# A change to a kernel

A Trainium2 kernel in Tile for eight cores. Each change is traced through the code before it is run; then its result is given, and at the end why.

## The inputs

From the reference program:

~~~python
D_MODEL = 1024
BATCH = 1
SEQ = 512
DEPTH = 1
HEAD_DIM = 64
NSA_HEADS = 8
NSA_KV_HEADS = 2
SWA_HEADS = 8
SWA_KV_HEADS = 2
N_HEADS = NSA_HEADS + SWA_HEADS
MIX_WIDTH = N_HEADS * HEAD_DIM
CMP_LEN = 32
CMP_STRIDE = 16
CMP_HIDDEN = 128
SEL_LEN = 64
N_SEL = 16
NSA_WINDOW = 512
NSA_Q_BLOCK = 64
SWA_WINDOW = 128
SWA_Q_BLOCK = 128
D_FF = 2816
CONV_W = 3
PLE_DIM = 256
RMS_EPS = 1e-6
NEG_INF = -1e30
FORCE_BONUS = 1e6
NSA_Q_W = NSA_HEADS * HEAD_DIM
NSA_KV_W = NSA_KV_HEADS * HEAD_DIM
NSA_GATE_W = 3 * NSA_HEADS
SWA_Q_W = SWA_HEADS * HEAD_DIM
SWA_KV_W = SWA_KV_HEADS * HEAD_DIM
IN_SPLITS = [NSA_Q_W] + [NSA_KV_W] * 6 + [NSA_GATE_W, SWA_Q_W, SWA_KV_W, SWA_KV_W]
IN_WIDTH = sum(IN_SPLITS)
IN_SPLIT_POINTS = [int(v) for v in np.cumsum(IN_SPLITS)[:-1]]
kernel_name = 'hybrid_nsa_swa_sink_convffn_block'
_drawn_inputs = setup_float32
def setup_float32(seed: int = 0) -> dict:
    key = jax.random.key(0)
    ks = jax.random.split(key, 24)
    f32 = jnp.float32
    L = DEPTH
    def nrm(k, shape, scale):
        return jax.random.normal(k, shape, f32) * scale
    def gain(k):
        return 1.0 + 0.02 * jax.random.normal(k, (L, D_MODEL), f32)
    return {
        'x': nrm(ks[0], (BATCH, SEQ, D_MODEL), 1.0),
        'p': nrm(ks[1], (DEPTH, BATCH, SEQ, PLE_DIM), 1.0),
        'attn_pre_g': gain(ks[2]),
        'w_in': nrm(ks[3], (L, D_MODEL, IN_WIDTH), D_MODEL ** -0.5),
        'cmp_pe_k': nrm(ks[4], (L, CMP_LEN, HEAD_DIM), 0.02),
        'cmp_w1_k': nrm(ks[5], (L, CMP_LEN * HEAD_DIM, CMP_HIDDEN), (CMP_LEN * HEAD_DIM) ** -0.5),
        'cmp_w2_k': nrm(ks[6], (L, CMP_HIDDEN, HEAD_DIM), CMP_HIDDEN ** -0.5),
        'cmp_pe_v': nrm(ks[7], (L, CMP_LEN, HEAD_DIM), 0.02),
        'cmp_w1_v': nrm(ks[8], (L, CMP_LEN * HEAD_DIM, CMP_HIDDEN), (CMP_LEN * HEAD_DIM) ** -0.5),
        'cmp_w2_v': nrm(ks[9], (L, CMP_HIDDEN, HEAD_DIM), CMP_HIDDEN ** -0.5),
        'sinks': nrm(ks[10], (L, SWA_HEADS), 1.0),
        'w_o': nrm(ks[11], (L, MIX_WIDTH, D_MODEL), MIX_WIDTH ** -0.5),
        'attn_post_g': gain(ks[12]),
        'mlp_pre_g': gain(ks[13]),
        'w_gate_up': nrm(ks[14], (L, D_MODEL, 2 * D_FF), D_MODEL ** -0.5),
        'conv_w': nrm(ks[15], (L, CONV_W, D_FF), CONV_W ** -0.5),
        'conv_b': nrm(ks[16], (L, D_FF), 0.01),
        'w_down': nrm(ks[17], (L, D_FF, D_MODEL), D_FF ** -0.5),
        'mlp_post_g': gain(ks[18]),
        'w_ple': nrm(ks[19], (L, PLE_DIM, D_MODEL), PLE_DIM ** -0.5),
        'w_ple_gate': nrm(ks[20], (L, D_MODEL, D_MODEL), D_MODEL ** -0.5),
    }
def setup_float32(seed=0):
    import zlib
    import numpy as np
    out = dict(_drawn_inputs(seed))
    spreads = {}
    factors = {'cmp_pe_k': 8.0,
     'cmp_pe_v': 6.058,
     'attn_post_g': 3.629,
     'mlp_pre_g': 3.42,
     'conv_b': 23.411,
     'mlp_post_g': 18.652}
    for name, (base, spread) in spreads.items():
        noise = np.random.default_rng([zlib.crc32(name.encode()), seed]).standard_normal(out[name].shape)
        drawn = base * np.exp(spread * noise) if base else spread * noise
        out[name] = __import__('jax').numpy.asarray(drawn.astype(out[name].dtype))
    for name, factor in factors.items():
        out[name] = (out[name] * factor).astype(out[name].dtype)
    return out
def setup_inputs():
    return {k: jnp.asarray(v).astype(jnp.bfloat16) for k, v in setup_float32(0).items()}
~~~

## The kernel

This version passes the check below.

~~~python
import numpy as np
import concourse.bass as bass
from concourse import mybir
from concourse.libnrt import PhysicalAddress, get_dma_mask_from_physical, logical_to_physical_core_id
from concourse.kernels.custom_comms.subchip_allgather import plan
from concourse.kernels.custom_comms.operand import DstId, remote_transfer
BF = mybir.dt.bfloat16
F32 = mybir.dt.float32
ACT = mybir.ActivationFunctionType
ALU = mybir.AluOpType
AX = mybir.AxisListType
G8 = [list(range(8))]
EPS = 1e-6
NEG = -1e30
def input_shard_spec():
    return {}
def _slopes():
    s = np.exp2(-8.0 * (np.arange(16, dtype=np.float64) + 1.0) / 16)
    return np.stack([s[8:], s[:8]], axis=1).astype(np.float32)
def kernel(tc, ins, outs):
    nc = tc.nc
    out = outs[0]
    R = nc.partition_id()
    g64 = (R // 4) * 64
    q4 = R % 4
    q2 = (R // 2) % 2
    slopes_d = nc.inline_tensor(_slopes(), name="slopes")
    x = ins["x"][0]
    w_in = ins["w_in"][0].rearrange("(c p) f -> p c f", p=128)
    with tc.sbuf_pool(name="const", bufs=1) as cp, \
         tc.sbuf_pool(name="work", bufs=2) as wp, \
         tc.psum_pool(name="ps", bufs=1) as pp:
        def sb(shape, dt, name, tag=None):
            return cp.tile(shape, dt, name=name, tag=tag or name)
        def mmps(name="mm"):
            return pp.tile([128, 512], F32, tag="mm", name=name, bufs=4)
        def tpps(name="tp"):
            return pp.tile([128, 1024], BF, tag="mm", name=name, bufs=4)
        def ops(name="o"):
            return pp.tile([128, 512], F32, tag="o", name=name, bufs=4)
        E = mybir.EngineType
        order = tc.manual_schedule(engines={E.PE, E.Activation, E.DVE, E.SP, E.Pool})
        order.__enter__()
        def gate(dma, ins):
            tc.add_manual_dep(dma.ins, ins.ins.name,
                              mybir.DependencyInfo(mybir.DependencyClass.Sync, mybir.DependencyReason.DATA), reason="load gate")
        epst = sb([128, 1], F32, "epst")
        nc.vector.memset(epst[:], EPS)
        dmy = sb([128, 1], F32, "dmy")
        def preload(func):
            nc.scalar.activation(dmy[:], epst[:], func)
        idb = sb([128, 128], BF, "idb")
        nc.gpsimd.memset(idb[:], 0.0)
        nc.gpsimd.affine_select(idb[:], idb[:], pattern=[[-1, 128]], base=0, channel_multiplier=1,
                                compare_op=ALU.not_equal, fill=1.0)
        idf = sb([128, 128], F32, "idf")
        nc.vector.tensor_copy(idf[:], idb[:])
        onesb = sb([128, 128], BF, "onesb")
        nc.vector.memset(onesb[:], 1.0)
        sel = sb([128, 16], BF, "sel")
        nc.gpsimd.tensor_copy(sel[:], idb[:, bass.ds(R * 16, 16)])
        stage = sb([24, 128], BF, "stage")
        preload(ACT.Sqrt)
        xn = sb([128, 4, 1024], BF, "xn", "xnhall")
        nc.sync.dma_start(out=xn[:, 0, :], in_=x[0:128, :])
        stg0 = sb([8, 128], BF, "stg0")
        nc.scalar.dma_start(out=stg0[:], in_=ins["attn_pre_g"][0].rearrange("(c p) -> c p", p=128))
        for i, nm in enumerate(["attn_post_g", "mlp_pre_g", "mlp_post_g"]):
            nc.gpsimd.dma_start(out=stage[i * 8:(i + 1) * 8, :], in_=ins[nm][0].rearrange("(c p) -> c p", p=128))
        for i in range(1, 4):
            nc.sync.dma_start(out=xn[:, i, :], in_=x[i * 128:(i + 1) * 128, :])
        wkv = sb([128, 8, 128], BF, "wkv")
        nc.sync.dma_start(out=wkv[:, :, 0:64], in_=w_in[:, :, bass.ds(1024 + 128 * q4 - 512 * q2 + g64, 64)])
        nc.sync.dma_start(out=wkv[:, :, 64:128], in_=w_in[:, :, bass.ds(512 + 128 * q4 + 1048 * q2 + g64, 64)])
        wq = sb([128, 8, 128], BF, "wq")
        nc.sync.dma_start(out=wq[:, :, 0:64], in_=w_in[:, :, bass.ds(R * 64, 64)])
        nc.sync.dma_start(out=wq[:, :, 64:128], in_=w_in[:, :, bass.ds(1304 + R * 64, 64)])
        wgt = sb([128, 8, 3], BF, "wgt")
        nc.sync.dma_start(out=wgt[:], in_=w_in[:, :, bass.ds(1280 + R * 3, 3)])
        w1 = sb([128, 2, 32, 128], BF, "w1", "w1fall")
        w1d = [ins[nm][0].rearrange("(l d) h -> d l h", d=64) for nm in ("cmp_w1_k", "cmp_w1_v")]
        nc.sync.dma_start(out=w1[64:128, 0], in_=w1d[0])
        w2 = sb([128, 2, 64], BF, "w2")
        nc.sync.dma_start(out=w2[:, 0, :], in_=ins["cmp_w2_k"][0])
        nc.sync.dma_start(out=w2[:, 1, :], in_=ins["cmp_w2_v"][0])
        cvs = sb([4, 352], BF, "cvs")
        nc.sync.dma_start(out=cvs[0:3, :], in_=ins["conv_w"][0, :, bass.ds(R * 352, 352)])
        nc.sync.dma_start(out=cvs[3:4, :], in_=ins["conv_b"][0:1, bass.ds(R * 352, 352)])
        pes = sb([32, 128], BF, "pes")
        nc.gpsimd.dma_start(out=pes[:, 0:64], in_=ins["cmp_pe_k"][0])
        nc.gpsimd.dma_start(out=pes[:, 64:128], in_=ins["cmp_pe_v"][0])
        slp = sb([128, 2], F32, "slp")
        nc.gpsimd.dma_start(out=slp[:], in_=slopes_d[bass.ds(R, 1), :].to_broadcast([128, 2]))
        cst = sb([128, 1], BF, "cst")
        nc.gpsimd.dma_start(out=cst[:], in_=ins["sinks"][0:1, bass.ds(R, 1)].to_broadcast([128, 1]))
        pn = sb([128, 4, 256], BF, "pn")
        wo = sb([128, 8, 1024], BF, "wo")
        wg = sb([128, 8, 704], BF, "wg")
        wgd = ins["w_gate_up"][0].rearrange("(c p) f -> p c f", p=128)
        wd = sb([128, 3, 1024], BF, "wd")
        wpl = sb([128, 2, 1024], BF, "wpl")
        kio = sb([128, 512], F32, "kio", "kmg")
        nc.gpsimd.iota(kio[:], pattern=[[1, 512]], base=-384, channel_multiplier=0, allow_small_or_imprecise_dtypes=True)
        pio = sb([128, 4], F32, "pio")
        nc.gpsimd.iota(pio[:], pattern=[[-128, 4]], base=0, channel_multiplier=1, allow_small_or_imprecise_dtypes=True)
        cio = sb([128, 4, 31], F32, "cio")
        nc.gpsimd.iota(cio[:], pattern=[[0, 4], [16, 31]], base=31, channel_multiplier=0, allow_small_or_imprecise_dtypes=True)
        mD = sb([128, 128], BF, "mD")
        nc.gpsimd.memset(mD[:], 0.0)
        nc.gpsimd.affine_select(mD[:], mD[:], pattern=[[1, 128]], base=0, channel_multiplier=-1, compare_op=ALU.is_ge, fill=NEG)
        mS = sb([128, 128], BF, "mS")
        nc.gpsimd.memset(mS[:], 0.0)
        nc.gpsimd.affine_select(mS[:], mS[:], pattern=[[-1, 128]], base=-1, channel_multiplier=1, compare_op=ALU.is_ge, fill=NEG)
        vld = sb([128, 4], F32, "vld")
        nc.gpsimd.memset(vld[:], 1.0)
        nc.gpsimd.affine_select(vld[:], vld[:], pattern=[[128, 4]], base=-31, channel_multiplier=1, compare_op=ALU.is_ge, fill=0.0)
        def warm(n):
            f = ops("warm")
            for _ in range(n):
                nc.tensor.matmul(f[:], lhsT=idb[:], rhs=idb[:].unsqueeze(1).to_broadcast([128, 4, 128]), start=True, stop=True)
        def fill(n, f):
            for _ in range(n):
                nc.tensor.matmul(f[:], lhsT=idb[:], rhs=idb[:].unsqueeze(1).to_broadcast([128, 4, 128]), start=True, stop=True)
        xt = sb([128, 8, 512], BF, "xt")
        ss = sb([128, 4], F32, "ss")
        ms = sb([128, 4], F32, "ms")
        rr = sb([128, 4], F32, "rr")
        gn = sb([128, 32], F32, "gn")
        junk = wp.tile([128, 1024], BF, name="junk", bufs=1)
        warm(4)
        gpb = tpps("gpb")
        nc.tensor.transpose(gpb[:, 0:8], stg0[:], idb[0:8, 0:8])
        nc.vector.tensor_copy(gn[:, 0:8], gpb[:, 0:8])
        for i in range(4):
            tp = tpps()
            tq = tpps("tq") if i == 3 else tp
            for c in range(8):
                nc.tensor.transpose((tq if c > 5 else tp)[:, c * 128:(c + 1) * 128], xn[:, i, c * 128:(c + 1) * 128], idb[:])
            nc.scalar.activation(junk[:], xn[:, i, :], ACT.Square, accum_out=ss[:, i:i + 1])
            src = tp[:].rearrange("p (c t) -> p c t", c=8)
            if i == 3:
                nc.scalar.activation(ms[:], ss[:], ACT.Sqrt, scale=1.0 / 1024, bias=epst[:])
                nc.vector.reciprocal(rr[:], ms[:])
            nd = 6 if i == 3 else 8
            nc.vector.tensor_tensor(xt[:, 0:nd, i * 128:(i + 1) * 128], src[:, 0:nd], gn[:, 0:nd].unsqueeze(2).to_broadcast([128, nd, 128]), op=ALU.mult)
            for c in range(nd, 8):
                nc.scalar.activation(xt[:, c, i * 128:(i + 1) * 128], tq[:, c * 128:(c + 1) * 128], ACT.Copy, scale=gn[:, c:c + 1])
        def proj(w):
            ps = mmps("prj")
            for c in range(8):
                nc.tensor.matmul(ps[:], lhsT=w[:, c, :], rhs=xt[:, c, :], start=(c == 0), stop=(c == 7))
            return ps
        kvg = sb([128, 4, 544], BF, "kvg")
        og = sb([64, 8, 128], BF, "og")
        hall = [sb([128, 8, 256], BF, f"hall{h}") for h in range(2)]
        rb2 = sb([128, 8, 64], F32, "rb2")
        YP = ((0, 1), (2, 3), (4, 5), (6,), (7,))
        ytmp = [sb([128, 8, len(cc_), 64], BF, f"ytmp{p}") for p, cc_ in enumerate(YP)]
        block = tc.collective(replica_groups=G8, shared_outs=[kvg[:, :, 0:512], og[:], hall[0][:], hall[1][:], rb2[:]] + [t[:] for t in ytmp], sems=10)
        cc = block.__enter__()
        sems = cc.sems
        kvps = ops("kvps")
        rps = ops("rps")
        gtp = ops("gtp")
        def gates(tiles):
            for i in tiles:
                for c in range(8):
                    nc.tensor.matmul(gtp[:, i * 3:(i + 1) * 3], lhsT=xt[:, c, i * 128:(i + 1) * 128], rhs=wgt[:, c, :],
                                     start=(c == 0), stop=(c == 7))
        for i in range(4):
            if i == 2:
                for t in range(4):
                    nc.tensor.matmul(rps[:, t * 128:(t + 1) * 128], lhsT=rr[:, t:t + 1].to_broadcast([128, 128]), rhs=idf[:], start=True, stop=True)
            for c in range(8):
                nc.tensor.matmul(kvps[:, i * 128:(i + 1) * 128], lhsT=wkv[:, c, :], rhs=xt[:, c, i * 128:(i + 1) * 128], start=(c == 0), stop=(c == 7))
        rbc = sb([128, 512], F32, "rbc")
        nc.scalar.copy(rbc[:], rps[:])
        preload(ACT.Exp)
        kv = sb([128, 512], BF, "kv")
        nc.vector.tensor_tensor(kv[:], kvps[:], rbc[:], op=ALU.mult)
        sem = sems[0]
        for arm in tc.SwitchCoreId([mybir.EngineType.Pool], n=256):
            me = plan(4, arm.node_id_4 & 1)[arm.pa.phys]
            for w in [me.writes[me.rank ^ k] for k in (2, 3, 1, 0)]:
                pa = PhysicalAddress.from_phys(w.dst)
                cc.remote_dma_fused([remote_transfer(dst_ids=[DstId(rid=pa.rid, pnc=pa.pnc)], dma_engine_mask=0xffff,
                                                     remote_sem=sem.sem, src=kv[:], dst=kvg[:, me.rank, 0:512])])
        cc.wait_inc(sem, 64, acquire=[kvg[:, :, 0:512]])
        tN = sb([128, 512], F32, "tN", "tng")
        nc.vector.tensor_scalar(tN[:], kio[:], slp[:, 0:1], None, op0=ALU.mult)
        nc.gpsimd.affine_select(tN[:], tN[:], pattern=[[-1, 512]], base=384, channel_multiplier=1, compare_op=ALU.is_ge, fill=NEG)
        tS = sb([128, 256], F32, "tS")
        nc.vector.tensor_scalar(tS[:], kio[:, 256:512], slp[:, 1:2], None, op0=ALU.mult)
        nc.gpsimd.affine_select(tS[:], tS[:], pattern=[[-1, 256]], base=128, channel_multiplier=1, compare_op=ALU.is_ge, fill=NEG)
        nc.gpsimd.affine_select(tS[:], tS[:], pattern=[[1, 256]], base=-1, channel_multiplier=-1, compare_op=ALU.is_ge, fill=NEG)
        tC = sb([128, 4, 31], F32, "tC")
        nc.vector.tensor_scalar(tC[:], cio[:], slp[:, 0:1], None, op0=ALU.mult)
        nc.gpsimd.affine_select(tC[:], tC[:], pattern=[[128, 4], [-16, 31]], base=-31, channel_multiplier=1, compare_op=ALU.is_ge, fill=NEG)
        bN = sb([128, 4], F32, "bN")
        nc.vector.tensor_scalar(bN[:], pio[:], slp[:, 0:1], None, op0=ALU.mult)
        bS = sb([128, 2], F32, "bS")
        nc.vector.tensor_scalar(bS[:], pio[:, 0:2], slp[:, 1:2], None, op0=ALU.mult)
        skq = sb([128, 2], F32, "skq")
        nc.vector.tensor_tensor(skq[:, 0:1], bS[:, 0:1], cst[:], op=ALU.add)
        g_ = nc.vector.tensor_scalar(skq[:, 1:2], skq[:, 0:1], -1.0, None, op0=ALU.mult)
        gate(nc.sync.dma_start(out=w1[64:128, 1], in_=w1d[1]), g_)
        nc.sync.dma_start(out=wo[0:64], in_=ins["w_o"][0, 0:512].rearrange("(r d) f -> d r f", d=64))
        nc.sync.dma_start(out=wo[64:128], in_=ins["w_o"][0, 512:1024].rearrange("(r d) f -> d r f", d=64))
        nc.sync.dma_start(out=pn[:], in_=ins["p"][0, 0].rearrange("(t p) d -> p t d", t=4))
        qT = sb([128, 512], BF, "qT")
        pep = tpps("pep")
        nc.tensor.transpose(pep[64:128, 0:32], pes[:, 0:64], idb[0:32, 0:32])
        nc.tensor.transpose(pep[64:128, 32:64], pes[:, 64:128], idb[0:32, 0:32])
        nc.vector.tensor_copy(kvg[64:128, 0:2, 512:544], pep[64:128, 0:64].rearrange("p (j l) -> p j l", j=2))
        ps = proj(wq)
        nc.vector.scalar_tensor_tensor(qT[:], ps[:], 0.125, rbc[:], op0=ALU.mult, op1=ALU.mult)
        gates(range(4))
        gt = sb([128, 4, 3], F32, "gt")
        nc.vector.tensor_tensor(gt[:], gtp[:, 0:12].rearrange("p (t j) -> p t j", t=4), rr[:].unsqueeze(2).to_broadcast([128, 4, 3]), op=ALU.mult)
        nc.scalar.activation(gt[:], gt[:], ACT.Tanh, scale=0.5)
        nc.gpsimd.tensor_scalar(gt[:], gt[:], 0.5, 0.5, op0=ALU.mult, op1=ALU.add)
        nc.gpsimd.tensor_tensor(gt[:, :, 0], gt[:, :, 0], vld[:], op=ALU.mult)
        nmf = sb([128, 4, 4], F32, "nmf")
        nmb = sb([128, 4, 4], BF, "nmb")
        jb = wp.tile([128, 512], BF, name="jb", bufs=1)
        vn = sb([128, 4, 3, 65], BF, "vn")
        nc.gpsimd.memset(vn[:, :, :, 64:65], 1.0)
        vc = sb([31, 65], BF, "vc")
        nc.gpsimd.memset(vc[:, 64:65], 1.0)
        ab = []
        for k in range(3):
            a = sb([128, 520], BF, f"a{k}")
            nc.gpsimd.memset(a[:, 0:8], 0.0)
            ab.append(a)
        QK = {1: (qT[0:64], kvg[0:64, 2]), 2: (qT[0:64], kvg[0:64, 0]), 3: (qT[64:128], kvg[64:128, 2])}
        def s_mm(ty, tiles, bank):
            q, k = QK[ty]
            off, res = 0, {}
            for i in tiles:
                j0 = 0 if ty < 3 else max(i - 1, 0)
                n = (i + 1 - j0) * 128
                nc.tensor.matmul(bank[:, off:off + n], lhsT=q[:, i * 128:(i + 1) * 128], rhs=k[:, j0 * 128:j0 * 128 + n], start=True, stop=True)
                res[i] = (bank, off, n)
                off += n
            return res
        def s_max(ty, i, where):
            bank, off, n = where
            tab = tN[:, 512 - n:512] if ty < 3 else tS[:, 256 - n:256]
            nc.vector.tensor_tensor_reduce(jb[:, 0:n], bank[:, off:off + n], tab, scale=-1.0, scalar=3e38 if ty < 3 else skq[:, 1:2],
                                           op0=ALU.add, op1=ALU.min, accum_out=nmf[:, ty, i:i + 1])
            if i == 3:
                nc.vector.tensor_copy(nmb[:, ty, :], nmf[:, ty, :])
        PT = {}
        class pass2:
            def __init__(self, ty, ds):
                self.ty, self.ds = ty, ds
                self.st = mmps("st")
                self.n, self.pos = 0, {}
                for d in ds:
                    self.pos[d] = self.n
                    self.n += 4 - d
            def scores(self):
                q, k = QK[self.ty]
                return [lambda c=(self.pos[d] + j) * 128, j=j, d=d: nc.tensor.matmul(
                            self.st[:, c:c + 128], lhsT=k[:, j * 128:(j + 1) * 128], rhs=q[:, (j + d) * 128:(j + d + 1) * 128],
                            start=(c == 0), stop=False) for d in self.ds for j in range(4 - d)]
            def cut(self):
                for d in self.ds:
                    msk = mD if d == 0 else (mS if self.ty == 3 else None)
                    if msk is not None:
                        nc.tensor.matmul(self.st[:, self.pos[d] * 128:(self.pos[d] + 4 - d) * 128], lhsT=idb[:],
                                         rhs=msk[:].unsqueeze(1).to_broadcast([128, 4 - d, 128]), start=False, stop=False)
            def shift(self):
                for d in self.ds:
                    for j in range(4 - d):
                        c = (self.pos[d] + j) * 128
                        nc.tensor.matmul(self.st[:, c:c + 128], lhsT=nmb[:, self.ty, j + d:j + d + 1].to_broadcast([128, 128]), rhs=idb[:],
                                         start=False, stop=(c == (self.n - 1) * 128))
            def expo(self):
                for d in self.ds:
                    n = (4 - d) * 128
                    pt = sb([128, 512], BF, f"pt{self.ty}{d}")
                    nc.scalar.activation(pt[:, 0:n], self.st[:, self.pos[d] * 128:self.pos[d] * 128 + n], ACT.Exp,
                                         bias=(bN if self.ty < 3 else bS)[:, d:d + 1])
                    PT[self.ty, d] = pt
        def zipped(*lists):
            for _, _, f in sorted((i / len(l), n, f) for n, l in enumerate(lists) for i, f in enumerate(l)):
                f()
        hid = [sb([128, 31], F32, f"hid{j}") for j in range(2)]
        hsq = [sb([128, 31], F32, f"hsq{j}") for j in range(2)]
        hb = [sb([128, 31], BF, f"hb{j}") for j in range(2)]
        hbias = sb([128, 2], F32, "hbias")
        def comp_hid(hp, j):
            src = kvg[64:128, j].rearrange("p (n l) -> p n l", l=16)
            return [lambda l=l: nc.tensor.matmul(hp[:, 0:33], lhsT=w1[64:128, j, l, :],
                                                 rhs=src[:, 0:33, l] if l < 16 else src[:, 1:34, l - 16],
                                                 start=(l == 0), stop=(l == 31)) for l in range(32)]
        def comp_in(hp, j):
            nc.scalar.copy(hbias[:, j:j + 1], hp[:, 32:33])
            nc.scalar.activation(hsq[j][:], hp[:, 0:31], ACT.Square, bias=hbias[:, j:j + 1])
            nc.scalar.activation(hid[j][:], hp[:, 0:31], ACT.Identity, bias=hbias[:, j:j + 1])
            nc.gpsimd.tensor_scalar(hsq[j][:], hsq[j][:], 0.044715, 1.0, op0=ALU.mult, op1=ALU.add)
            nc.gpsimd.tensor_tensor(hsq[j][:], hsq[j][:], hid[j][:], op=ALU.mult)
        def comp_out(j):
            nc.scalar.activation(hsq[j][:], hsq[j][:], ACT.Tanh, scale=0.7978845608028654)
            nc.gpsimd.tensor_scalar(hsq[j][:], hsq[j][:], 1.0, None, op0=ALU.add)
            nc.gpsimd.tensor_tensor(hb[j][:], hsq[j][:], hid[j][:], op=ALU.mult)
        def pv(ty, o, i):
            sl, vi = {1: (1, 0), 2: (2, 1), 3: (3, 2)}[ty]
            dd = range(i + 1) if ty < 3 else range(2 if i else 1)
            for d in dd:
                nc.tensor.matmul(o[:, i * 65:(i + 1) * 65], lhsT=PT[ty, d][:, (i - d) * 128:(i - d + 1) * 128],
                                 rhs=vn[:, i - d, vi, :], start=(d == 0), stop=(d == dd[-1]))
        def v4(o):
            return o[:, 0:260].rearrange("p (t e) -> p t e", t=4)
        onat = sb([128, 4, 128], BF, "onat")
        W = sb([128, 3, 4], F32, "W")
        acc = sb([128, 4, 64], F32, "acc")
        acc2 = sb([128, 4, 64], F32, "acc2")
        def weigh(ty, o, dst):
            nc.vector.reciprocal(W[:, ty, :], v4(o)[:, :, 64])
            nc.vector.tensor_tensor(W[:, ty, :], W[:, ty, :], gt[:, :, ty], op=ALU.mult)
            nc.vector.tensor_tensor(dst[:], v4(o)[:, :, 0:64], W[:, ty, :].unsqueeze(2).to_broadcast([128, 4, 64]), op=ALU.mult)
        warm(2)
        bA, bB, bC = mmps("s"), mmps("s"), mmps("s")
        xA, xB = ops("sx"), ops("sx")
        vtp = pp.tile([128, 1024], BF, tag="o", name="vtp", bufs=4)
        hp0 = ops("hp0")
        S1 = s_mm(1, (0, 2), bA)
        S3 = s_mm(3, (0, 1), xA)
        S1.update(s_mm(1, (1,), bB))
        S3.update(s_mm(3, (2, 3), xB))
        S1.update(s_mm(1, (3,), bC))
        for i in (0, 2, 1, 3):
            s_max(1, i, S1[i])
        zipped(comp_hid(hp0, 0))
        comp_in(hp0, 0)
        for i in range(4):
            nc.tensor.transpose(vtp[:, i * 128:(i + 1) * 128], kvg[:, 3, i * 128:(i + 1) * 128], idb[:])
        for i in range(4):
            nc.tensor.transpose(vtp[:, 512 + i * 64:512 + (i + 1) * 64], kvg[0:64, 1, i * 128:(i + 1) * 128], idb[0:64, 0:64])
        nc.scalar.copy(vn[:, :, 0::2, 0:64], vtp[:, 0:512].rearrange("p (t j d) -> p t j d", t=4, j=2))
        comp_out(0)
        for i in range(4):
            s_max(3, i, S3[i])
        st10 = pass2(1, (0,))
        zipped(st10.scores())
        st10.cut()
        b1, b0 = mmps("s"), mmps("s")
        S2 = s_mm(2, (1,), b1)
        fill(1, b0)
        S2.update(s_mm(2, (0, 2), b0))
        st10.shift()
        st10.expo()
        st11 = pass2(1, (1,))
        S2.update(s_mm(2, (3,), ops("s")))
        hp1 = ops("hp1")
        zipped(st11.scores())
        for i in (1, 0, 2, 3):
            s_max(2, i, S2[i])
        st11.shift()
        st11.expo()
        nc.tensor.matmul(hp0[0:64, 64:95], lhsT=w2[:, 0, :], rhs=hb[0][:], start=True, stop=True)
        kcT = sb([64, 31], BF, "kcT")
        nc.scalar.activation(kcT[:], hp0[0:64, 64:95], ACT.Copy, scale=0.5)
        st12 = pass2(1, (2, 3))
        st30 = pass2(3, (0,))
        zipped(st30.scores(), st12.scores())
        st12.shift()
        st30.cut()
        st30.shift()
        st12.expo()
        for i in range(4):
            nc.tensor.matmul(hp0[:, 192 + i * 31:192 + (i + 1) * 31], lhsT=qT[0:64, i * 128:(i + 1) * 128], rhs=kcT[:], start=True, stop=True)
        csf = sb([128, 4, 31], F32, "csf")
        nc.scalar.copy(csf[:].rearrange("p t n -> p (t n)"), hp0[:, 192:316])
        st30.expo()
        nc.gpsimd.tensor_tensor(csf[:], csf[:], tC[:], op=ALU.add)
        nc.vector.tensor_reduce(nmf[:, 0, :], csf[:], axis=AX.X, op=ALU.max)
        nc.gpsimd.tensor_tensor(csf[:], csf[:], nmf[:, 0, :].unsqueeze(2).to_broadcast([128, 4, 31]), op=ALU.subtract)
        st31 = pass2(3, (1,))
        st20 = pass2(2, (0,))
        st21 = pass2(2, (1,))
        st22 = pass2(2, (2, 3))
        zipped(st31.scores(), st20.scores())
        st31.cut()
        st31.shift()
        st31.expo()
        zipped(comp_hid(hp1, 1), st21.scores() + st22.scores())
        st20.cut()
        nc.vector.tensor_copy(hbias[:, 1:2], hp1[:, 32:33])
        nc.vector.tensor_scalar(hid[1][:], hp1[:, 0:31], hbias[:, 1:2], None, op0=ALU.add)
        nc.vector.tensor_tensor(hsq[1][:], hid[1][:], hid[1][:], op=ALU.mult)
        nc.vector.tensor_scalar(hsq[1][:], hsq[1][:], 0.044715, 1.0, op0=ALU.mult, op1=ALU.add)
        nc.vector.tensor_tensor(hsq[1][:], hsq[1][:], hid[1][:], op=ALU.mult)
        nc.scalar.copy(vn[:, :, 1, 0:64], vtp[:, 512:768].rearrange("p (t d) -> p t d", t=4))
        for t in (st20, st21, st22):
            t.shift()
            t.expo()
            if t is st20:
                nc.scalar.activation(hsq[1][:], hsq[1][:], ACT.Tanh, scale=0.7978845608028654)
                cpb = sb([128, 4, 31], BF, "cpb")
                nc.scalar.activation(cpb[:], csf[:], ACT.Exp)
                esk = sb([128, 4], F32, "esk")
                nc.scalar.activation(esk[:], nmb[:, 3, :], ACT.Exp, bias=skq[:, 0:1])
        oS = ops("oS")
        for i in range(4):
            pv(1, oS, i)
        nc.vector.scalar_tensor_tensor(hb[1][:], hsq[1][:], 1.0, hid[1][:], op0=ALU.add, op1=ALU.mult)
        weigh(1, oS, acc)
        oX = ops("oX")
        for i in range(4):
            pv(3, oX, i)
        nc.tensor.matmul(hp1[0:31, 128:192], lhsT=hb[1][:], rhs=w2[:, 1, :], start=True, stop=True)
        nc.vector.tensor_scalar(vc[:, 0:64], hp1[0:31, 128:192], 0.5, None, op0=ALU.mult)
        ctp = pp.tile([128, 1024], BF, tag="o", name="ctp", bufs=4)
        for i in range(4):
            nc.tensor.transpose(ctp[0:31, i * 128:(i + 1) * 128], cpb[:, i, :], idb[:])
        cpt = sb([31, 512], BF, "cpt")
        nc.scalar.copy(cpt[:], ctp[0:31, 0:512])
        nc.vector.tensor_tensor(esk[:], esk[:], v4(oX)[:, :, 64], op=ALU.add)
        nc.vector.reciprocal(esk[:], esk[:])
        for i in range(4):
            nc.scalar.activation(onat[:, i, 64:128], oX[:, i * 65:i * 65 + 64], ACT.Copy, scale=esk[:, i:i + 1])
        oC = ops("oC")
        for i in range(4):
            nc.tensor.matmul(oC[:, i * 65:(i + 1) * 65], lhsT=cpt[:, i * 128:(i + 1) * 128], rhs=vc[:], start=True, stop=True)
        weigh(0, oC, acc2)
        nc.gpsimd.tensor_tensor(acc[:], acc[:], acc2[:], op=ALU.add)
        oW = ops("oW")
        for i in range(4):
            pv(2, oW, i)
        nc.vector.reciprocal(W[:, 2, :], v4(oW)[:, :, 64])
        nc.vector.tensor_tensor(W[:, 2, :], W[:, 2, :], gt[:, :, 2], op=ALU.mult)
        for i in range(4):
            nc.vector.scalar_tensor_tensor(onat[:, i, 0:64], oW[:, i * 65:i * 65 + 64], W[:, 2, i:i + 1], acc[:, i, :], op0=ALU.mult, op1=ALU.add)
        own = mmps("own")
        ow = own[:].rearrange("p (c a t) -> p c a t", c=8, t=4)
        for c in range(8):
            for t in range(4):
                nc.tensor.matmul(ow[:, c, :, t], lhsT=xn[:, t, c * 128:(c + 1) * 128], rhs=sel[:], start=True, stop=True)
        ownp = mmps("ownp")
        ow = ownp[:, 0:128].rearrange("p (c a t) -> p c a t", c=2, t=4)
        for c in range(2):
            for t in range(4):
                nc.tensor.matmul(ow[:, c, :, t], lhsT=pn[:, t, c * 128:(c + 1) * 128], rhs=sel[:], start=True, stop=True)
        misc = tpps("misc")
        nc.tensor.transpose(misc[:, 0:24], stage[:], idb[0:24, 0:24])
        for k in range(3):
            n = 128 if k < 2 else 96
            nc.tensor.transpose(misc[0:n, 32 + 4 * k:36 + 4 * k], cvs[:, k * 128:k * 128 + n], idb[0:4, 0:4])
        cv = sb([128, 3, 4], F32, "cv")
        nc.scalar.copy(gn[:, 8:32], misc[:, 0:24])
        nc.scalar.copy(cv[:, 0:2].rearrange("p k j -> p (k j)"), misc[:, 32:40])
        nc.scalar.copy(cv[0:96, 2], misc[0:96, 40:44])
        xo = sb([128, 512], BF, "xo")
        nc.scalar.copy(xo[:], own[:])
        pT = sb([128, 2, 64], BF, "pT")
        nc.scalar.copy(pT[:].rearrange("p c t -> p (c t)"), ownp[:, 0:128])
        sem = sems[1]
        inc = cc.remote_dma_broadcast_einops(og[:], onat[:], remote_sem=sem, rearrange="R (S a) t c -> S (a t) R c")
        cc.wait_inc(sem, inc, acquire=[og[:]])
        preload(ACT.Sqrt)
        def bc(r, n=8):
            return r[:].unsqueeze(1).to_broadcast([128, n, 64])
        def v3(t):
            return t.rearrange("p (c t) -> p c t", t=64)
        def gb(lo, n=8):
            return gn[:, lo:lo + n].unsqueeze(2).to_broadcast([128, n, 64])
        GG = sb([128, 8], F32, "GG")
        nc.gpsimd.tensor_tensor(GG[:], gn[:, 8:16], gn[:, 16:24], op=ALU.mult)
        xoG = sb([128, 512], F32, "xoG", "tng")
        nc.gpsimd.tensor_tensor(v3(xoG[:]), v3(xo[:]), gb(16), op=ALU.mult)
        warm(1)
        otp = tpps("otp")
        for r in range(8):
            t_og = nc.tensor.transpose(otp[:, r * 64:(r + 1) * 64], og[:, r, :], idb[0:64, 0:64])
        d = nc.sync.dma_start(out=wg[:, :, 0:352], in_=wgd[:, :, bass.ds(R * 352, 352)])
        gate(d, t_og)
        nc.sync.dma_start(out=wg[:, :, 352:704], in_=wgd[:, :, bass.ds(2816 + R * 352, 352)])
        oT = sb([128, 8, 64], BF, "oT")
        nc.vector.tensor_copy(oT[:].rearrange("p r t -> p (r t)"), otp[:, 0:512])
        HS = (slice(0, 256), slice(256, 512))
        def tokmm(ps, w, rhs, nk):
            for c in range(8):
                for k in range(nk):
                    nc.tensor.matmul(ps[:, c * 64:(c + 1) * 64], lhsT=w[:, k, c * 128:(c + 1) * 128], rhs=rhs[:, k, :],
                                     start=(k == 0), stop=(k == nk - 1))
        def inv_rms(srcs, name, mid=None):
            sq = wp.tile([128, 512], BF, name="sq")
            sp = ops("sp")
            for h in range(2):
                nc.scalar.activation(sq[:, HS[h]], srcs[h], ACT.Square)
                for c in range(4 * h, 4 * h + 4):
                    nc.tensor.matmul(sp[:, 0:64], lhsT=onesb[:], rhs=sq[:, c * 64:(c + 1) * 64], start=(c == 0), stop=(c == 7))
            if mid:
                mid()
            m = sb([128, 64], F32, name + "m")
            nc.scalar.activation(m[:], sp[:, 0:64], ACT.Sqrt, scale=1.0 / 1024, bias=epst[:])
            r = sb([128, 64], F32, name)
            nc.vector.reciprocal(r[:], m[:])
            return r
        mx = [mmps(f"mx{h}") for h in range(2)]
        for c in range(8):
            for k in range(8):
                nc.tensor.matmul(mx[c // 4][:, (c % 4) * 64:(c % 4 + 1) * 64], lhsT=wo[:, k, c * 128:(c + 1) * 128], rhs=oT[:, k, :],
                                 start=(k == 0), stop=(k == 7))
        wpg = sb([128, 8, 1024], BF, "wpg", "wo")
        mgg = sb([128, 512], F32, "mgg", "kmg")
        def mk_mgg():
            for h in range(2):
                nc.vector.tensor_tensor(v3(mgg[:, HS[h]]), v3(mx[h][:, 0:256]), GG[:, 4 * h:4 * h + 4].unsqueeze(2).to_broadcast([128, 4, 64]), op=ALU.mult)
        r1 = inv_rms([mx[0][:, 0:256], mx[1][:, 0:256]], "r1", mk_mgg)
        x1 = sb([128, 512], F32, "x1")
        h2 = sb([128, 512], BF, "h2")
        warm(18)
        for h in range(2):
            nc.vector.tensor_tensor(v3(mgg[:, HS[h]]), v3(mgg[:, HS[h]]), bc(r1, 4), op=ALU.mult)
            nc.vector.tensor_tensor(h2[:, HS[h]], mgg[:, HS[h]], xoG[:, HS[h]], op=ALU.add)
            inc = cc.remote_dma_broadcast_einops(hall[h][:], h2[:, HS[h]], remote_sem=sems[2 + h], repeat="R p f -> S p R f")
        for h in range(2):
            nc.vector.tensor_tensor(v3(x1[:, HS[h]]), v3(mx[h][:, 0:256]), gb(8 + 4 * h, 4), op=ALU.mult)
        nc.vector.tensor_tensor(v3(x1[:]), v3(x1[:]), bc(r1), op=ALU.mult)
        nc.vector.tensor_tensor(x1[:], x1[:], xo[:], op=ALU.add)
        r2 = inv_rms([x1[:, HS[0]], x1[:, HS[1]]], "r2")
        preload(ACT.Gelu_apprx_tanh)
        inc2 = cc.remote_dma_broadcast_einops(rb2[:], r2[:], remote_sem=sems[4], repeat="R p f -> S p R f")
        cc.wait_inc(sems[2], inc, acquire=[hall[0][:]])
        cc.wait_inc(sems[3], inc, acquire=[hall[1][:]])
        cc.wait_inc(sems[4], inc2, acquire=[rb2[:]])
        rb2f = rb2[:].rearrange("p r t -> p (r t)")
        hv = [t[:].rearrange("p r (c t) -> p r c t", c=4) for t in hall]
        def gu(ps, col, m, cs):
            for c in cs:
                t = nc.tensor.matmul(ps[0:m, :], lhsT=wg[:, c, col:col + m], rhs=hv[c // 4][:, :, c % 4, :], start=(c == 0), stop=(c == 7))
            return t
        NF = (128, 128, 96)
        gk = []
        ges = []
        for k in range(3):
            n = NF[k]
            a = ab[k]
            gk.append(mmps(f"g{k}"))
            t_gu = gu(gk[k], k * 128, n, range(8))
            if k == 0:
                d = nc.sync.dma_start(out=wd[:, 0:2], in_=ins["w_down"][0, bass.ds(R * 352, 256)].rearrange("(k p) d -> p k d", p=128))
                gate(d, t_gu)
                nc.sync.dma_start(out=wd[0:96, 2], in_=ins["w_down"][0, bass.ds(R * 352 + 256, 96)])
                nc.sync.dma_start(out=wpl[:], in_=ins["w_ple"][0].rearrange("(c p) f -> p c f", p=128))
                for kk in range(2):
                    nc.sync.dma_start(out=wpg[:, 4 * kk:4 * kk + 4], in_=ins["w_ple_gate"][0, kk * 512:(kk + 1) * 512].rearrange("(c p) f -> p c f", p=128))
            nc.vector.tensor_tensor(a[0:n, 8:520], gk[k][0:n, :], rb2f[0:n, :], op=ALU.mult)
            src = a[0:n, 8 + 504:8 + 512].rearrange("p (s t) -> p s t", t=4)[:, :, 0:3]
            dst = a[0:n, 0:8].rearrange("p (s t) -> p s t", t=4)[:, :, 1:4]
            nc.vector.tensor_copy(dst, src)
            y = wp.tile([128, 512], F32, name="y")
            nc.scalar.activation(y[0:n], a[0:n, 8:520], ACT.Identity, scale=cv[0:n, k, 2:3], bias=cv[0:n, k, 3:4])
            nc.vector.scalar_tensor_tensor(y[0:n], a[0:n, 4:516], cv[0:n, k, 1:2], y[0:n], op0=ALU.mult, op1=ALU.add)
            nc.vector.scalar_tensor_tensor(y[0:n], a[0:n, 0:512], cv[0:n, k, 0:1], y[0:n], op0=ALU.mult, op1=ALU.add)
            ge = wp.tile([128, 512], F32, name="ge", bufs=3)
            nc.scalar.activation(ge[0:n], y[0:n], ACT.Gelu_apprx_tanh)
            nc.gpsimd.tensor_tensor(ge[0:n], ge[0:n], rb2f[0:n, :], op=ALU.mult)
            ges.append(ge)
        aas = []
        for k in range(3):
            n = NF[k]
            pu = mmps(f"u{k}")
            gu(pu, 352 + k * 128, n, range(8))
            aa = sb([128, 512], BF, f"aa{k}")
            nc.vector.tensor_tensor(aa[0:n], pu[0:n, :], ges[k][0:n], op=ALU.mult)
            aas.append(aa)
        ych = [ops(f"y{c}") for c in range(3)] + [mmps(f"y{c}") for c in range(3, 6)]
        yb = sb([128, 8, 512], BF, "yb", "xnhall")
        def down(c, k):
            n = 128 if k < 2 else 96
            nc.tensor.matmul(ych[c][:], lhsT=wd[0:n, k, c * 128:(c + 1) * 128], rhs=aas[k][0:n, :], start=(k == 0), stop=(k == 2))
        for k in range(2):
            for c in range(6):
                down(c, k)
        for c in range(8):
            if c >= 6:
                ych.append(mmps(f"y{c}"))
                down(c, 0)
                down(c, 1)
            down(c, 2)
            if c == 7:
                nc.vector.tensor_copy(yb[:, c, 0:256], ych[c][:, 0:256])
                nc.scalar.copy(yb[:, c, 256:512], ych[c][:, 256:512])
            elif c % 2:
                nc.vector.tensor_copy(yb[:, c, :], ych[c][:])
            else:
                nc.scalar.copy(yb[:, c, :], ych[c][:])
            for p, cs_ in enumerate(YP):
                if cs_[-1] == c:
                    inc = cc.remote_dma_broadcast_einops(ytmp[p][:], yb[:, cs_[0]:c + 1, :], remote_sem=sems[5 + p], rearrange="R p c (S q) -> S p R c q")
        for p in range(5):
            cc.wait_inc(sems[5 + p], inc, acquire=[ytmp[p][:]])
        block.__exit__(None, None, None)
        preload(ACT.Sqrt)
        ep = ops("ep")
        tokmm(ep, wpl, pT, 2)
        eh = sb([128, 512], F32, "eh")
        nc.vector.tensor_scalar(eh[:], ep[:], 0.5, None, op0=ALU.mult)
        yp = [mmps(f"yp{h}") for h in range(2)]
        for p, cs_ in enumerate(YP):
            o = (cs_[0] % 4) * 64
            for r in range(8):
                nc.tensor.matmul(yp[cs_[0] // 4][:, o:o + 64 * len(cs_)], lhsT=idb[:], rhs=ytmp[p][:, r].rearrange("p c t -> p (c t)"),
                                 start=(cs_[0] % 4 == 0 and r == 0), stop=(cs_[-1] % 4 == 3 and r == 7))
        yg = sb([128, 512], F32, "yg")
        def mk_yg():
            for h in range(2):
                nc.vector.tensor_tensor(v3(yg[:, HS[h]]), v3(yp[h][:, 0:256]), gb(24 + 4 * h, 4), op=ALU.mult)
        r3 = inv_rms([yp[0][:, 0:256], yp[1][:, 0:256]], "r3", mk_yg)
        preload(ACT.Tanh)
        x2b = sb([128, 512], BF, "x2b")
        x2 = sb([128, 512], F32, "x2")
        warm(4)
        for h in range(2):
            nc.vector.tensor_tensor(v3(yg[:, HS[h]]), v3(yg[:, HS[h]]), bc(r3, 4), op=ALU.mult)
            nc.vector.tensor_tensor(x2b[:, HS[h]], yg[:, HS[h]], x1[:, HS[h]], op=ALU.add)
        nc.gpsimd.tensor_tensor(x2[:], yg[:], x1[:], op=ALU.add)
        gp = [mmps(f"gp{h}") for h in range(2)]
        def gpm(h, k0):
            for k in range(k0, k0 + 4):
                for c in range(4):
                    nc.tensor.matmul(gp[h][:, c * 64:(c + 1) * 64], lhsT=wpg[:, k, (4 * h + c) * 128:(4 * h + c + 1) * 128],
                                     rhs=x2b[:, k * 64:(k + 1) * 64], start=(k == 0 and c == 0), stop=(k == 7 and c == 3))
        gpm(0, 0)
        gpm(1, 0)
        gpm(0, 4)
        gpm(1, 4)
        th = sb([128, 512], F32, "th")
        ob = sb([128, 512], BF, "ob")
        fo = sb([128, 512], BF, "fo")
        od = out[0].rearrange("(t r a) (h f) -> h a t r f", t=4, r=8, h=2)
        with tc.collective(replica_groups=G8, shared_outs=[yb[:]], sems=2) as cc:
            sems = cc.sems
            for h in range(2):
                nc.scalar.activation(th[:, HS[h]], gp[h][:, 0:256], ACT.Tanh, scale=0.5)
            for h in range(2):
                s = HS[h]
                P = slice(h * 64, h * 64 + 64)
                nc.vector.scalar_tensor_tensor(th[:, s], th[:, s], 1.0, eh[:, s], op0=ALU.add, op1=ALU.mult)
                nc.vector.tensor_tensor(ob[:, s], th[:, s], x2[:, s], op=ALU.add)
                fps = tpps("fps")
                for c in range(4):
                    nc.tensor.transpose(fps[P, c * 128:(c + 1) * 128], ob[:, h * 256 + c * 64:h * 256 + (c + 1) * 64], idb[:])
                nc.scalar.copy(fo[P, :], fps[P, 0:512])
                for arm in tc.SwitchCoreId([mybir.EngineType.Pool], n=256):
                    r = arm.logical % 8
                    dst = logical_to_physical_core_id(arm.logical - r, arm.node_id_4 & 1, trn_type="TRN2")
                    mask = get_dma_mask_from_physical(arm.pa.phys, dst)
                    pa = PhysicalAddress.from_phys(dst)
                    cc.remote_dma_fused([remote_transfer(dst_ids=[DstId(rid=pa.rid, pnc=pa.pnc)], dma_engine_mask=mask,
                                                         remote_sem=sems[h].sem, src=fo[P, :], dst=yb[P, r, :])])
                    if h == 1 and r == 0:
                        for g in range(2):
                            cc.wait_inc(sems[g], 4 * 16 + 4 * 8, acquire=[yb[g * 64:g * 64 + 64]])
        od = out[0].rearrange("(t r a) (h f) -> h a t r f", t=4, r=8, h=2)
        for h in range(2):
            for t in range(4):
                (nc.sync if t % 2 else nc.scalar).dma_start(out=od[h, :, t], in_=yb[h * 64 + t:h * 64 + 64:4])
        order.__exit__(None, None, None)
~~~

## The check

Each version is built for the chip and then run in the instruction-level simulator with its race detector on. The run must end, and the outputs must be finite and agree with the reference within bounds. A version can fail by a data race, a semaphore race, a deadlock, NaN or inf, wrong values, a read of memory that it has not written, or a refusal by the build. The simulator fills memory that was never written with NaN and refuses most reads of bytes that still belong to an earlier tile. Tile gives a tile its slot at its first write; tiles of one tag take their slots in the order in which the code first writes them, while other ready work may be reordered; a deadlock over slots is found when the kernel is built.

## Change 1, to the kernel above

~~~diff
--- before.py
+++ after.py
@@ -571,6 +571,7 @@
             aas.append(aa)
         ych = [ops(f"y{c}") for c in range(3)] + [mmps(f"y{c}") for c in range(3, 6)]
         yb = sb([128, 8, 512], BF, "yb", "xnhall")
+        res = [t[:].rearrange("p r f -> p (r f)").rearrange("p (t f) -> p t f", t=4) for t in hall]
         def down(c, k):
             n = 128 if k < 2 else 96
             nc.tensor.matmul(ych[c][:], lhsT=wd[0:n, k, c * 128:(c + 1) * 128], rhs=aas[k][0:n, :], start=(k == 0), stop=(k == 2))
@@ -633,8 +634,7 @@
         th = sb([128, 512], F32, "th")
         ob = sb([128, 512], BF, "ob")
         fo = sb([128, 512], BF, "fo")
-        od = out[0].rearrange("(t r a) (h f) -> h a t r f", t=4, r=8, h=2)
-        with tc.collective(replica_groups=G8, shared_outs=[yb[:]], sems=2) as cc:
+        with tc.collective(replica_groups=G8, shared_outs=[hall[0][:], hall[1][:]], sems=2) as cc:
             sems = cc.sems
             for h in range(2):
                 nc.scalar.activation(th[:, HS[h]], gp[h][:, 0:256], ACT.Tanh, scale=0.5)
@@ -642,7 +642,8 @@
                 s = HS[h]
                 P = slice(h * 64, h * 64 + 64)
                 nc.vector.scalar_tensor_tensor(th[:, s], th[:, s], 1.0, eh[:, s], op0=ALU.add, op1=ALU.mult)
-                nc.vector.tensor_tensor(ob[:, s], th[:, s], x2[:, s], op=ALU.add)
+                nc.vector.tensor_tensor(ob[:, s].rearrange("p (c t a) -> p c a t", c=4, t=4), th[:, s].rearrange("p (c a t) -> p c a t", c=4, t=4),
+                                        x2[:, s].rearrange("p (c a t) -> p c a t", c=4, t=4), op=ALU.add)
                 fps = tpps("fps")
                 for c in range(4):
                     nc.tensor.transpose(fps[P, c * 128:(c + 1) * 128], ob[:, h * 256 + c * 64:h * 256 + (c + 1) * 64], idb[:])
@@ -652,13 +653,14 @@
                     dst = logical_to_physical_core_id(arm.logical - r, arm.node_id_4 & 1, trn_type="TRN2")
                     mask = get_dma_mask_from_physical(arm.pa.phys, dst)
                     pa = PhysicalAddress.from_phys(dst)
-                    cc.remote_dma_fused([remote_transfer(dst_ids=[DstId(rid=pa.rid, pnc=pa.pnc)], dma_engine_mask=mask,
-                                                         remote_sem=sems[h].sem, src=fo[P, :], dst=yb[P, r, :])])
+                    for t in range(4):
+                        cc.remote_dma_fused([remote_transfer(dst_ids=[DstId(rid=pa.rid, pnc=pa.pnc)], dma_engine_mask=mask, remote_sem=sems[h].sem,
+                                                             src=fo[h * 64 + t * 16:h * 64 + t * 16 + 16, :], dst=res[h][r * 16:r * 16 + 16, t, :])])
                     if h == 1 and r == 0:
                         for g in range(2):
-                            cc.wait_inc(sems[g], 4 * 16 + 4 * 8, acquire=[yb[g * 64:g * 64 + 64]])
-        od = out[0].rearrange("(t r a) (h f) -> h a t r f", t=4, r=8, h=2)
+                            cc.wait_inc(sems[g], 4 * (4 * 16 + 4 * 8), acquire=[hall[g][:]])
+        od = out[0].rearrange("(t p) (h f) -> h p t f", t=4, h=2)
         for h in range(2):
-            for t in range(4):
-                (nc.sync if t % 2 else nc.scalar).dma_start(out=od[h, :, t], in_=yb[h * 64 + t:h * 64 + 64:4])
+            for u in range(2):
+                (nc.sync if u else nc.scalar).dma_start(out=od[h, :, 2 * u:2 * u + 2], in_=res[h][:, 2 * u:2 * u + 2, :])
         order.__exit__(None, None, None)
~~~

### Trace

1. Hunks in order.
 - Hunk 1 adds `res`, a pair of views over `hall[0]` and `hall[1]` (tags `hall0`, `hall1`); no new tile.
 - Hunk 2 drops an unused `od` and changes the second collective's `shared_outs` from `yb` to both `hall` tiles; `sems=2` stays.
 - Hunk 3 makes the add into `ob` permute its columns.
 - Hunk 4 replaces one transfer of 64 partitions by four of 16 partitions into `res[h]`, raises the wait to `4 * (4 * 16 + 4 * 8)`, changes the acquire, redefines `od`, and issues four output DMAs in place of eight.

2. Views. `hall[h]` is [128, 8, 256] bf16, so `p (r f)` has 2048 elements and `(t f)` with t=4 gives f=512. The view is [128, 4, 512], contiguous per partition and 4096 bytes long. `res[h][:, t, :]` covers elements 512t to 512t+511. For t=3 the last is 2047, inside the row. No step crosses partitions outside dim 0. Bounds are clean.

3. Token layout before the change. `sel` is `idb[:, bass.ds(R * 16, 16)]`, and `ow[:, c, :, t]` with `p (c a t)` puts token 128t+16R+a at column 64c+4a+t. `xo`, `x1`, `x2`, `eh` and `th` all carry that order. Does the new add keep values paired? Both inputs are read as `p (c a t) -> p c a t`, and the output is `p (c t a) -> p c a t`.
 - Element (c=0, a=0, t=1): inputs at column 1, output at 16.
 - Element (1, 5, 2): inputs at 64+20+2=86, output at 64+32+5=101.
 - Element (3, 15, 3): 255 to 255.
 
 All 256 columns of `s` are written exactly once, so the transposes read no unwritten byte.

4. Is the operand legal on the vector engine? Each access pattern has dim 0 for partitions and three free dims [4, 16, 4]; the output steps are 64, 1, 16 and the input steps 64, 4, 1. The Trainium skill's page on DVE scalar operands and state names the tensor-tensor layout as three 3-D patterns, and its SBUF page says the partition count is carried separately from the step/count pairs. Three free dims therefore fit. All three operands are in SBUF and start at partition 0; the output is bf16 at 2-byte alignment. The strided output only costs speed.

5. Transpose and copy. `fps[P, c*128:...]` takes `ob` columns 256h+64c to 256h+64c+63, so row 64h+16t+a of `fo` now holds token 128t+16R+a, and column 128c+p holds feature 512h+128c+p. `fo[P, :]` is written by `nc.scalar.copy(fo[P, :], fps[P, 0:512])` before the sends. The h=0 sends read partitions 0 to 63 while the h=1 copy writes 64 to 127, which are disjoint.

6. Transfer destinations. The source is `fo[h*64 + t*16 : +16, :]`, the destination `res[h][r*16 : r*16+16, t, :]`, both [16, 512].
 - r=0, t=0: partitions 0 to 15, elements 0 to 511.
 - r=3, t=2: 48 to 63, elements 1024 to 1535.
 - r=7, t=3: 112 to 127, elements 1536 to 2047.
 
 The 32 blocks tile `hall[h]` without overlap. Source and destination start on different partitions, which is new for `remote_dma_fused` here, although the einops broadcast into `og` already changes partitions: 16 source partitions of `onat` become 64 rows `(a t)`. A DMA side is addressed independently, and partitions come from dim 0 on both sides. Nothing printed restricts it.

7. Semaphore counts. One transfer per sender formerly met `4 * 16 + 4 * 8` = 96, so four senders give 16 each and four give 8, by their engine masks. Could 16 rows leave an engine without a share and lose increments? Sixteen rows divide by 16 and by 8, giving 1 or 2 rows per engine, so each engine has data; the masks are the same as before, so the popcount is unchanged. Four transfers per sender raise the total to 4×96=384 on each of `sems[0]` and `sems[1]`. The wait is 384, the entire sum for that half. An incomplete subset cannot reach it, which is the condition the DMA page gives when several transfers share one semaphore.

8. Reuse of `hall`: can a peer overwrite bytes core 0 is still reading? The local readers are the `gu` matmuls via `hv`, for gate and up; their results feed `aas`, `down`, `yb` and the y broadcasts. The earlier remote writers are the h2 broadcasts, acquired by `cc.wait_inc(sems[2], inc, acquire=[hall[0][:]])` and its twin. The second collective lists both tiles in `shared_outs`, and its ready signals hold peers until those tiles are free. How that entry is built is not printed. Independently of it, a sender's `fo` needs `ytmp` filled from all cores, and core 0 sends its last part only after `down(7, 2)`, which follows every `gu` matmul on the tensor engine through `aas`. Since matmuls complete in program order and `yb` depends on them, the `gu` reads precede any peer's final `th`. The two orders agree.

9. The opposite direction: does removing `yb` from `shared_outs` drop a needed order? `yb` is now only copied into by the scalar and vector engines and read by the y broadcasts; nothing rewrites it. `xn` shares its tag but is last read by the `own` matmuls, before `yb`. No wait goes missing, and no pool slot changes.

10. Deadlock. Core 0 waits in the Pool arm at h=1 after issuing its own eight transfers. Peers never wait on core 0 in that block except for readiness, which needs completed `hall` accesses. The Pool queue holds four sends per arm where it held one, each of 16 short rows. No cycle appears.

11. Output. `od` as `(t p) (h f) -> h p t f` maps [p, t] to token 128t+p, and with p=16r+a this is the row of step 6. `od[h, :, 2u:2u+2]` and `res[h][:, 2u:2u+2, :]` are both [128, 2, 512]. u=0 takes t=0,1 and u=1 takes t=2,3; two h values complete the [512, 1024] output with no row named twice. The reads come after the acquire of `hall[g][:]`, whose range equals what is read.

12. On cores other than 0 no wait runs, and the same DMAs copy their own `hall`, filled by the h2 gather and acquired long before; the bytes are written and finite, and no peer sends there since `dst` is always the group's rank 0. That matches which core's result can be meaningful in the code.

13. Weighing. Layout, counts and operand shapes all close by arithmetic. The riskiest new access is the remote write into `hall` on core 0 after the `gu` reads; `shared_outs=[hall[0][:], hall[1][:]]` closes it, backed by the y dependency in step 8. What remains is unseen builder behaviour over finer remote transfers. The forecast is a pass.

Verdict before the run: it passes the check (chance of passing: 85 in 100).

### Result

The version passed the check.

## Why change 1 passed

A near version read memory that it had not written, or went out of bounds:

~~~text
concourse.bass_interp.WorkerFailure: Worker process crashed during simulation: 2 (exit code 1), 3 (exit code 1), 4 (exit code 1), 5 (exit code 1), 6 (exit code 1), 7 (exit code 1)
Worker 2 raised RuntimeError: Attempt to read data for sbuf tensor res0_2046 (id: 121) accessed memory that's uninitialized
(The other workers' errors are in this exception's `raised`, and on stderr.)
~~~

From that version to this one:

~~~diff
--- before.py
+++ after.py
@@ -572,5 +572,5 @@
         ych = [ops(f"y{c}") for c in range(3)] + [mmps(f"y{c}") for c in range(3, 6)]
         yb = sb([128, 8, 512], BF, "yb", "xnhall")
-        res = [sb([128, 4, 512], BF, f"res{h}") for h in range(2)]
+        res = [t[:].rearrange("p r f -> p (r f)").rearrange("p (t f) -> p t f", t=4) for t in hall]
         def down(c, k):
             n = 128 if k < 2 else 96
@@ -635,5 +635,5 @@
         ob = sb([128, 512], BF, "ob")
         fo = sb([128, 512], BF, "fo")
-        with tc.collective(replica_groups=G8, shared_outs=[res[0][:], res[1][:]], sems=2) as cc:
+        with tc.collective(replica_groups=G8, shared_outs=[hall[0][:], hall[1][:]], sems=2) as cc:
             sems = cc.sems
             for h in range(2):
@@ -659,5 +659,5 @@
                     if h == 1 and r == 0:
                         for g in range(2):
-                            cc.wait_inc(sems[g], 4 * (4 * 16 + 4 * 8), acquire=[res[g][:]])
+                            cc.wait_inc(sems[g], 4 * (4 * 16 + 4 * 8), acquire=[hall[g][:]])
         od = out[0].rearrange("(t p) (h f) -> h p t f", t=4, h=2)
         for h in range(2):
~~~

The place most easily broken is the output copy on cores other than the group's rank 0. Every result is sent to `arm.logical - r`, and `wait_inc` stands under `if h == 1 and r == 0`. Yet the closing `dma_start(out=od[h, :, 2 * u:2 * u + 2], in_=res[h][:, 2 * u:2 * u + 2, :])` runs on all cores. Where no peer writes `res[h]`, its bytes must already be written.

The line that ensures this is `res = [t[:].rearrange(...)... for t in hall]`. Every core's `hall` was filled whole by the h2 broadcasts and read by the gate and up matmuls. The other cores copy out stale, finite h2 values, and the pass shows that this is accepted.

The near version had `res = [sb([128, 4, 512], BF, f"res{h}") for h in range(2)]`. Its message names `res0_2046` as uninitialized on worker 2, with workers 3 to 7 also crashed. The reader is the output copy, since no other line reads `res` locally. Worker 1 is not in the list, and the message does not say why.

The rule, that never-written memory may as a rule not be read, comes from the check and the message. The earlier kernel was protected because each core wrote its own `yb` before copying it out.

On a chip. No chip run of this version is shown, and a pass in the simulator leaves that open.

The trace in hindsight. The forecast was right. Step 12 decided it: "the same DMAs copy their own `hall`, filled by the h2 gather". Step 13 nevertheless ranked the remote write as the riskiest access.

Step 10 is false: "Core 0 waits in the Pool arm at h=1". `cc.wait_inc` executes nothing there; later accesses to `hall` wait. Step 12's "On cores other than 0 no wait runs" is false too: an access after the join waits for the largest announced count, 4 × (64 + 32) = 384, with the other arms padded up to it.

Step 7's rows per engine and step 8's ready signals rest on unprinted builder behaviour. The pass settles the four-transfer count and the reuse of `hall` for the simulator only.

To carry over. When a result is gathered onto one core but every core executes the output copy, check that the copied buffer is fully written on the cores that receive nothing; replacing a used tile by a fresh one can remove that.
